# A change to a kernel

A Trainium2 kernel in Tile. Each change is traced through the code before it is run; then its result is given, and at the end why.

## The inputs

From the reference program:

~~~python
D_MODEL = 1024
BATCH = 1
SEQ = 1024
DEPTH = 2
CHUNK = 64
N_AB = (DEPTH + 1) // 2
N_C = DEPTH // 2
RMS_EPS = 1e-6
RG_WIDTH = D_MODEL
RG_BLOCKS = 16
RG_BLOCK = RG_WIDTH // RG_BLOCKS
RG_CONV = 4
RG_C = 8.0
HG_HEADS = 8
HG_DK = D_MODEL // HG_HEADS
HG_DV = D_MODEL // HG_HEADS
HG_KW = HG_HEADS * HG_DK
HG_VW = HG_HEADS * HG_DV
AB_SPLITS = (RG_WIDTH, RG_WIDTH, HG_KW, HG_KW, HG_VW, HG_VW)
AB_IN = sum(AB_SPLITS)
AB_OUT = RG_WIDTH + HG_VW
RW_HEAD = 64
RW_HEADS = D_MODEL // RW_HEAD
RW_WIDTH = RW_HEADS * RW_HEAD
RW_DECAY_LORA = 64
RW_AAA_LORA = 64
RW_GN_EPS = 64e-5
kernel_name = "hybrid_rglru_hgrn2_rwkv7_trunk"
_first_inputs = setup_inputs
_narrow_inputs = setup_inputs
~~~

The reference program's inputs, by name, type and shape:

~~~text
x: float32 [1, 1024, 1024]
pre_norm: float32 [2, 1024]
post_norm: float32 [2, 1024]
ab_w_in: float32 [1, 1024, 6144]
ab_w_out: float32 [1, 2048, 1024]
rg_conv_w: float32 [1, 4, 1024]
rg_conv_b: float32 [1, 1024]
rg_w_a: float32 [1, 16, 64, 64]
rg_b_a: float32 [1, 1024]
rg_w_x: float32 [1, 16, 64, 64]
rg_b_x: float32 [1, 1024]
rg_lambda: float32 [1, 1024]
hg_lower_bounds: float32 [3, 1024]
hg_out_norm: float32 [1, 128]
rw_mu: float32 [1, 6, 1024]
rw_w_in: float32 [1, 4, 1024, 1024]
rw_w_out: float32 [1, 1024, 1024]
rw_w0: float32 [1, 1024]
rw_w1: float32 [1, 1024, 64]
rw_w2: float32 [1, 64, 1024]
rw_a0: float32 [1, 1024]
rw_a1: float32 [1, 1024, 64]
rw_a2: float32 [1, 64, 1024]
rw_k_k: float32 [1, 1024]
rw_k_a: float32 [1, 1024]
rw_r_k: float32 [1, 16, 64]
rw_ln_w: float32 [1, 1024]
rw_ln_b: float32 [1, 1024]
~~~

## The kernel

This version passes the check below. Parts that the changes do not touch are left out, as marked.

~~~python
from contextlib import ExitStack
import concourse.bass as bass
import concourse.tile as tile
from concourse import mybir
from concourse.masks import make_identity
F32 = mybir.dt.float32
F32R = mybir.dt.float32r
U8 = mybir.dt.uint8
AF = mybir.ActivationFunctionType
ALU = mybir.AluOpType
AX = mybir.AxisListType
PSUM = bass.MemoryType.PSUM
DRAM = bass.MemoryType.DRAM
P = 128
S = 1024
D = 1024
KT = D // P
HALF = 512
EPS = 1e-6
GN_EPS = 64e-5
KAPPA = 0.6065306597126334
VECS = ["pre0", "pre1", "cw0", "cw1", "cw2", "cw3", "cb", "ba", "bx", "lam", "lb0", "lb1", "lb2",
        "mu0", "mu1", "mu2", "mu3", "mu4", "mu5", "w0", "a0", "kk", "ka", "rk"]
VIDX = {n: i * KT for i, n in enumerate(VECS)}
NV = len(VECS) * KT
class Steps:
    def __init__(self, gen, parts):
        self.gen, self.parts = gen, parts
    def __next__(self):
        return next(self.gen)
class Net:
    def __init__(self, tc, ctx, a, out):
        self.tc, self.nc, self.ctx, self.a, self.out = tc, tc.nc, ctx, a, out
        self.const = ctx.enter_context(tc.tile_pool(name="const", bufs=1))
        self.dram = ctx.enter_context(tc.tile_pool(name="dram", bufs=1, space=DRAM))
        self.psx = ExitStack()
        self.psd = self.psx.enter_context(self.pool("psd", 4, space=PSUM))
        self.pss = self.psx.enter_context(self.pool("pss", 4, space=PSUM))
        self.dps = lambda: self.psd.tile([P, HALF], F32, name="mm")
        self.consts()
        self.mgd = self.dram.tile([2 * KT, P, S], F32, name="mgd")
        self.x1d = self.dram.tile([S, D], F32, name="x1d")
# ... lines 43 to 47 left out
        self.u1ctx = ExitStack()
# ... lines 49 to 59 left out
    def pool(self, name, bufs, **kw):
        return self.tc.tile_pool(name=name, bufs=bufs, reuse_waits="tile", **kw)
    def consts(self):
        nc, c = self.nc, self.const
        self.ident = c.tile([P, P], F32, name="ident")
        make_identity(nc, self.ident)
        self.vec = c.tile([P, NV], F32, name="vec")
        nc.sync.dma_start(out=self.vec, in_=self.a["vec"])
        self.mhalf = c.tile([P, 64], F32, name="mhalf")
        nc.vector.memset(self.mhalf, -0.5)
        self.gnorm = c.tile([P, 1], F32, name="gnorm")
        nc.sync.dma_start(out=self.gnorm, in_=self.a["gnorm"])
    def v(self, name, e):
        i = VIDX[name] + e
        return self.vec[:, i:i + 1]
    def mask_from(self, pool, tmp, name, shape, conds):
# ... lines 76 to 79 left out
        m = tmp.tile([P, n], F32, name="mask_f")
# ... lines 81 to 87 left out
        u = pool.tile([P, n], U8, name=name)
        nc.vector.tensor_copy(u, m)
        return u
    def weights(self, cx, name, units, bufs):
        self.wp = cx.enter_context(self.pool(name, bufs))
        self.order, self.ahead = list(units), None
    def load_unit(self):
        nc, i = self.nc, self.order.pop(0)
        parts = []
        for h in range(2):
            w = self.wp.tile([P, 1024], F32, name="w", bufs=2)
            nc.gpsimd.dma_start(out=w, in_=self.a["W"][i, :, h * 1024:(h + 1) * 1024])
            hi = self.wp.tile([P, 1024], F32R, name="wh")
            nc.scalar.copy(hi, w)
            lo = self.wp.tile([P, 1024], F32R, name="wl")
            nc.gpsimd.tensor_sub(lo, w, hi.bitcast(F32))
            parts.append((hi, lo))
        return parts
    def unit(self):
        w = self.ahead or self.load_unit()
        self.ahead = self.load_unit() if self.order else None
        return w
    def split(self, x, hi, lo, eng=None):
        self.nc.scalar.copy(hi, x)
        (eng or self.nc.vector).tensor_sub(lo, x, hi.bitcast(F32))
    def dense_t2(self, w, e, uh, ul, th):
        nc = self.nc
        ps = self.psd.tile([P, HALF], F32, name="mm")
# ... lines 116 to 125 left out
    def dense_t(self, *args):
        g = self.dense_t2(*args)
        try:
            while True:
                next(g)
        except StopIteration as e:
            return e.value
    def dense_n(self, w, uh, ul, tt):
        nc = self.nc
        ps = self.dps()[:, 0:256]
        sl = slice(tt % 4 * P, (tt % 4 + 1) * P)
        for k in range(KT):
            a, b = uh[tt // 4][k][:, sl], ul[tt // 4][k][:, sl]
            c = slice(k % 4 * 256, (k % 4 + 1) * 256)
            h, l = w[k // 4][0][:, c], w[k // 4][1][:, c]
            nc.tensor.matmul(ps, lhsT=a, rhs=h, start=(k == 0), stop=False)
            nc.tensor.matmul(ps, lhsT=a, rhs=l, start=False, stop=False)
            nc.tensor.matmul(ps, lhsT=b, rhs=h, start=False, stop=(k == KT - 1))
        return ps
    def rstd(self, pool, ss, n, scale, eps):
        nc = self.nc
        r = pool.tile([P, n], F32, name="rstd")
        nc.gpsimd.tensor_scalar(r, ss, scale, eps, ALU.mult, ALU.add)
        nc.gpsimd.tensor_tensor(r, r, self.mhalf[:, 0:n], ALU.pow)
        return r
    def rstd2(self, pool, ss, n, scale, eps):
        nc = self.nc
        v, r, t = (pool.tile([P, n], F32, name=f"{k}{n}") for k in ("rv", "rr", "rt"))
        nc.vector.tensor_scalar(v, ss, scale, eps, ALU.mult, ALU.add)
        nc.scalar.activation(r, v, AF.Sqrt)
        nc.vector.reciprocal(r, r)
        nc.vector.tensor_mul(t, r, r)
        nc.vector.scalar_tensor_tensor(t, t, -0.5, v, ALU.mult, ALU.mult)
        nc.vector.scalar_tensor_tensor(r, t, 1.5, r, ALU.add, ALU.mult)
        return r
    def norm_rows(self, pool, x, sq):
        nc = self.nc
        ss = pool.tile([P, 1], F32, name="ss")
        nc.scalar.activation(sq, x, AF.Square, accum_out=ss)
        return self.rstd(pool, ss, 1, 1.0 / D, EPS)
    def layer0(self):
        tc, nc, a = self.tc, self.nc, self.a
        with ExitStack() as cx:
# ... lines 169 to 171 left out
            u3 = lambda n: [up.tile([P, KT, HALF], F32R, name=n) for _ in range(2)]
            uh3, ul3 = u3("uh"), u3("ul")
            uh, ul = ([[t[:, k, :] for k in range(KT)] for t in u] for u in (uh3, ul3))
            with ExitStack() as c2:
                xp = c2.enter_context(self.pool("xp", 3))
                gain = xp.tile([P, D], F32, name="gain", bufs=1)
                for tt in range(8):
                    x = xp.tile([P, D], F32, name="x")
# ... lines 180 to 182 left out
                    sq = xp.tile([P, D], F32, name="sq", bufs=2)
# ... lines 184 to 186 left out
                    for kh in range(2):
                        ps = self.pss.tile([P, 4, P], F32, name="sm")
# ... lines 189 to 197 left out
    def hgrn(self, cx, uh, ul):
# ... lines 199 to 203 left out
        lb = c.tile([P, KT], F32, name="lb")
        olb = c.tile([P, KT], F32, name="olb")
        e = [c.tile([P, KT], F32, name=f"lbe{i}") for i in range(3)]
        l = [self.vec[:, VIDX[f"lb{i}"]:VIDX[f"lb{i}"] + KT] for i in range(3)]
        mx = c.tile([P, KT], F32, name="lbm")
# ... lines 209 to 220 left out
        for b in (1, 2, 4, 8, 16):
# ... lines 222 to 224 left out
            lev[b] = c.tile([P, 256], U8, name=f"m_l{b}")
# ... lines 226 to 228 left out
        def dense():
            for j in range(4):
                VG = []
                for name in ("V", "G"):
                    w = self.unit()
                    VG.append([big.tile([P, 4, 256], F32, name=name) for _ in range(2)])
                    for tt in range(8):
# ... lines 236 to 239 left out
                        else:
                            sg = hp.tile([P, 256], F32, name="sg")
# ... lines 242 to 247 left out
                for th in range(2):
                    tr = []
                    for hd in range(2):
                        hh = 2 * j + hd
                        pq = yield from self.dense_t2(wq, hd, uh, ul, th)
                        sg = hp.tile([P, HALF], F32, name="sgq")
                        nc.scalar.activation(sg, pq, AF.Sigmoid)
                        Q = hp.tile([P, HALF], F32, name="Q", bufs=4)
                        nc.vector.tensor_mul(Q, pq, sg)
                        pf = yield from self.dense_t2(wf, hd, uh, ul, th)
                        F = hp.tile([P, HALF], F32, name="F", bufs=4)
                        nc.scalar.activation(F, pf, AF.Sigmoid)
                        nc.vector.tensor_scalar(F, F, olb[:, hh:hh + 1], lb[:, hh:hh + 1], ALU.mult, ALU.add)
                        K = hp.tile([P, HALF], F32, name="K", bufs=4)
# ... lines 262 to 266 left out
        for _ in dense():
# ... lines 268 to 272 left out
    def advance(gens):
        try:
            next(gens[0])
        except StopIteration:
            gens.pop(0)
    def hgrn_half(self, hp, stp, th, tr, st, diag, lev):
        nc = self.nc
        ST, tot = [], []
        for Q, F, K, V, G, row in tr:
            S_ = hp.tile([P, 4, P], F32, name="ST", bufs=4)
            nc.gpsimd.memset(S_, 0.0)
            ps = self.pss.tile([P, 4, P], F32, name="sm")
# ... lines 285 to 292 left out
        for b in (1, 2, 4, 8, 16, 32, 64):
            n = 64 // b
            for i, (Q, F, K, V, G, row) in enumerate(tr):
                Qv = Q.rearrange("p (c n two b) -> p c n two b", c=4, two=2, b=b)
                ps = self.pss.tile([P, 4, 64], F32, name="sm")
# ... lines 298 to 317 left out
            for i, (Q, F, K, V, G, row) in enumerate(tr):
                N = 4 * n
# ... lines 320 to 326 left out
                nt = hp.tile([P, N], F32, name=f"tot{b}")
# ... lines 328 to 330 left out
        for i, (Q, F, K, V, G, row) in enumerate(tr):
            ps = self.pss.tile([P, 4, P], F32, name="sm")
            for c in range(4):
                nc.tensor.transpose(ps[:, c, :], K[:, c * P:(c + 1) * P], self.ident)
            KN = hp.tile([P, 4, P], F32, name="KN")
            nc.scalar.copy(KN, ps)
            pz = self.pss.tile([P, 4, P], F32, name="sm")
            for c in range(4):
                nc.tensor.matmul(pz[:, c, :], lhsT=KN[:, c, :], rhs=V[:, c, :], start=True, stop=True)
            po = self.pss.tile([P, 4, P], F32, name="sm")
            s = st[i]
            for c in range(4):
# ... lines 343 to 345 left out
                ns = stp.tile([P, P], F32, name=f"st{i}")
# ... lines 347 to 353 left out
            sq = hp.tile([P, 4, P], F32, name="sqo")
            nc.scalar.activation(sq, po, AF.Square)
            ms = hp.tile([P, 4], F32, name="ms")
            nc.vector.tensor_reduce(ms, sq, AX.X, ALU.add)
            r = self.rstd(hp, ms, 4, 1.0 / P, EPS)
            OG = sq
# ... lines 360 to 362 left out
            ps = self.pss.tile([P, 4, P], F32, name="sm")
            for c in range(4):
                nc.tensor.transpose(ps[:, c, :], OG[:, c, :], self.ident)
            M = hp.tile([P, HALF], F32, name="sgq")
            nc.scalar.mul(M, ps.rearrange("p c t -> p (c t)"), self.gnorm)
            nc.sync.dma_start(out=self.mgd[row, :, th * HALF:(th + 1) * HALF], in_=M)
    def rglru(self, cx, uh, ul):
# ... lines 370 to 372 left out
        t = [sp.tile([P, KT], F32, name=f"sp{i}") for i in range(4)]
# ... lines 374 to 386 left out
        cneg = c.tile([P, KT], F32, name="cneg")
        cpos = c.tile([P, KT], F32, name="cpos")
# ... lines 389 to 392 left out
        for nm in ("rg_w_a", "rg_w_x"):
            w = sp.tile([P, KT, P], F32, name="bd_" + nm)
# ... lines 395 to 400 left out
        for j in range(4):
# ... lines 402 to 404 left out
            for e2 in range(2):
                e = 2 * j + e2
                XP = rp.tile([P, 4 + S], F32, name="XP", bufs=2)
                nc.gpsimd.memset(XP[:, 0:4], 0.0)
                for th in range(2):
                    ps = self.dense_t(wx, e2, uh, ul, th)
                    nc.scalar.copy(XP[:, 4 + th * HALF:4 + (th + 1) * HALF], ps)
                    xc = rp.tile([P, HALF], F32, name="xc")
# ... lines 413 to 419 left out
                    for i, bn in ((0, "ba"), (1, "bx")):
                        ps = self.pss.tile([P, HALF], F32, name="sm")
                        nc.tensor.matmul(ps, lhsT=bd[i][:, e, :], rhs=xc, start=True, stop=True)
                        gt = rp.tile([P, HALF], F32, name=f"gate{i}")
# ... lines 424 to 427 left out
            for e2 in range(2):
                for th in range(2):
                    ps = self.dense_t(wg, e2, uh, ul, th)
                    sg = rp.tile([P, HALF], F32, name="sgr")
# ... lines 432 to 435 left out
            for e, th, xc, gr, gi in inst:
                T = rp.tile([P, HALF], F32, name="T")
                nc.scalar.activation(T, gr, AF.Tanh, scale=cpos[:, e:e + 1])
                nc.scalar.activation(gr, gr, AF.Exp, scale=cneg[:, e:e + 1])
                a2 = rp.tile([P, HALF], F32, name="a2")
# ... lines 441 to 445 left out
            for (e, th, xc, gr, gi), T, sg in zip(inst, Ws, gs):
                nc.scalar.activation(T, T, AF.Sqrt)
                nc.vector.tensor_mul(xc, xc, T)
                H = rp.tile([P, HALF], F32, name="H", bufs=2)
# ... lines 450 to 454 left out
    def out0(self, cx):
        tc, nc, a = self.tc, self.nc, self.a
        up = self.u1pool
        self.ut = [up.tile([P, 1 + S], F32, name="ut") for _ in range(KT)]
# ... lines 459 to 462 left out
        mp = cx.enter_context(self.pool("mg", 16))
        rp = cx.enter_context(self.pool("rows", 1))
        self.mt = rp
        post = rp.tile([P, D], F32, name="post", bufs=1)
        nc.sync.dma_start(out=post, in_=a["rows"][0:1, :].broadcast_to([P, D]))
        for th in range(2):
            mh, ml = {}, {}
            for kg in order:
                for k4 in range(4):
                    k = kg * 4 + k4
                    m = mp.tile([P, HALF], F32, name="m", bufs=2)
                    nc.sync.dma_start(out=m, in_=self.mgd[k, :, th * HALF:(th + 1) * HALF])
                    mh[k] = mp.tile([P, HALF], F32R, name="mh")
                    ml[k] = mp.tile([P, HALF], F32R, name="ml")
                    self.split(m, mh[k], ml[k])
            Y = [rp.tile([P, D], F32, name="Y", bufs=4) for _ in range(4)]
            for dh in range(2):
                ps = [self.psd.tile([P, HALF], F32, name="mm") for _ in range(4)]
# ... lines 481 to 494 left out
            for t4 in range(4):
                tt = th * 4 + t4
                y = Y[t4]
                x = rp.tile([P, D], F32, name="xr")
                nc.sync.dma_start(out=x, in_=a["x"][tt * P:(tt + 1) * P, :])
                sq = rp.tile([P, D], F32, name="sq1")
# ... lines 501 to 506 left out
            for k in range(KT):
                ps = self.pss.tile([P, HALF], F32, name="sm")
# ... lines 509 to 514 left out
    def mix(self, p, k, th, out):
        nc = self.nc
        o = 1 + th * HALF
        u, sh = self.ut[k][:, o:o + HALF], self.ut[k][:, o - 1:o - 1 + HALF]
        nc.scalar.mul(out, u, self.omu[:, p * KT + k:p * KT + k + 1])
        nc.vector.scalar_tensor_tensor(out, sh, self.v(f"mu{p}", k), out, ALU.mult, ALU.add)
    def mix_parts(self, mp, p, th, eng=None):
        parts = [], []
        def steps():
            for k in range(KT):
                for x, n in zip(parts, "hl"):
                    x.append(mp.tile([P, HALF], F32R, name=f"x{n}{th}"))
                m = self.mt.tile([P, HALF], F32, name="mix", bufs=2)
                self.mix(p, k, th, m)
                self.split(m, parts[0][k], parts[1][k], eng)
                yield
        return Steps(steps(), parts)
    def mixes(self, mp, p, th, eng=None):
        hi = [mp.tile([P, HALF], F32R, name=f"xh{th}") for _ in range(KT)]
        lo = [mp.tile([P, HALF], F32R, name=f"xl{th}") for _ in range(KT)]
        for k in range(KT):
            m = self.mt.tile([P, HALF], F32, name="mix", bufs=2)
            self.mix(p, k, th, m)
            self.split(m, hi[k], lo[k], eng)
        return hi, lo
    def layer1_consts(self):
        nc, c = self.nc, self.const
        self.egc = c.tile([P, 16, KT], F32, name="egc")
        self.bon = c.tile([P, 8, 2, KT], F32, name="bon")
        self.omu = c.tile([P, 6 * KT], F32, name="omu")
# ... lines 545 to 547 left out
        self.hw0, self.ha0, self.hka, self.omka = (c.tile([P, KT], F32, name=n) for n in ("hw0", "ha0", "hka", "omka"))
# ... lines 549 to 552 left out
    def layer1_proj(self):
        tc, nc, a = self.tc, self.nc, self.a
        dt = lambda n, s: self.dram.tile(s, F32, name=n)
# ... lines 556 to 564 left out
        both = lambda x, y: ((x[0], y[0]), (x[1], y[1]))
        with ExitStack() as cx:
            self.weights(cx, "wp2", range(32, 48), 4)
            mp = cx.enter_context(self.pool("mx", KT))
            with ExitStack() as c2:
                lp = c2.enter_context(self.pool("lora", 1))
                l2 = lp.tile([P, D], F32, name="l2")
                nc.sync.dma_start(out=l2, in_=a["lora2"])
                LT = lp.tile([P, S], F32, name="LT")
                with ExitStack() as c3:
                    self.mt = c3.enter_context(self.pool("mt", 2))
                    l1 = self.mt.tile([P, KT, P], F32, name="l1", bufs=1)
                    nc.sync.dma_start(out=l1, in_=a["lora1"])
                    hi, lo = both(self.rmix, self.mixes(mp, 0, 1))
                    def receptance(w, j, th):
                        for e2 in range(2):
                            ps = self.dense_t(w, e2, hi, lo, th)
                            o = self.mt.tile([P, HALF], F32, name="r")
                            nc.scalar.copy(o, ps)
                            nc.sync.dma_start(out=self.rd[2 * j + e2, :, th * HALF:(th + 1) * HALF], in_=o)
# ... lines 585 to 589 left out
                    for th in range(2):
                        sl = slice(th * HALF, (th + 1) * HALF)
                        ps = [self.pss.tile([P, HALF], F32, name="sm") for _ in range(2)]
                        for k in range(KT):
                            for i in range(2):
                                r = slice(i * 64, (i + 1) * 64)
                                m = self.mt.tile([P, HALF], F32, name="mix")
# ... lines 597 to 608 left out
                with ExitStack() as c3:
                    kp = c3.enter_context(self.pool("kp", 2))
                    self.sel = kp.tile([P, 2], F32, name="sel", bufs=1)
                    nc.vector.memset(self.sel, 0.0)
                    nc.vector.memset(self.sel[0:64, 0:1], 1.0)
                    nc.vector.memset(self.sel[64:128, 1:2], 1.0)
                    rks = kp.tile([P, KT, 2], F32, name="rks", bufs=1)
# ... lines 616 to 619 left out
                    cst = kp.tile([P, 8, 64], F32, name="cst", bufs=1)
                    nc.gpsimd.memset(cst, 1.0)
                    nc.gpsimd.memset(cst[:, :, 0:1], 0.0)
                    self.rks, self.cst, self.LT, self.l2 = rks, cst, LT, l2
                    self.psd = c3.enter_context(self.pool("psd2", 3, space=PSUM))
                    self.pss = c3.enter_context(self.pool("pss2", 2, space=PSUM))
                    run = []
                    advance = lambda: [g for g in run if next(g, True) is None]
                    order = [(j, th) for j in range(2) for th in range(2)] + [(2, 0), (3, 0), (2, 1), (3, 1)]
                    w, self.mt, self.vgb = {}, kp, 2
                    v0, v1 = (self.mix_parts(mp, 2, th, nc.gpsimd) for th in range(2))
                    for j, th in order:
                        if j not in w:
                            w[j] = self.unit()
                        for e2 in range(2):
                            e = 2 * j + e2
                            pk = self.dense_t(w[j], e2, hi, lo, th)
                            R = kp.tile([P, HALF], F32, name="R", bufs=3)
                            nc.sync.dma_start(out=R, in_=self.rd[e, :, th * HALF:(th + 1) * HALF])
                            run.append(self.prep(kp, e, th, pk, R))
                            run = advance()
                            if j > 1 and th == 1:
                                next(v0), next(v0)
                    vh, vl = both(v0.parts, v1.parts)
                    vw = self.unit()
                    for tt in range(4):
                        run = advance()
                        self.vpiece(vw, vh, vl, 0, tt)
                        next(v1), next(v1)
            self.chain_phase(cx, mp, vh, vl, vw)
    def vpiece(self, w, hi, lo, j, tt):
        nc = self.nc
        ps = self.dense_n(w, hi, lo, tt)
        rs, cs = slice(tt * P, (tt + 1) * P), slice(j * 256, (j + 1) * 256)
        vo = self.mt.tile([P, 2, 256], F32, name="vg", bufs=self.vgb)
        o, vb = vo[:, 0], vo[:, 1]
        nc.scalar.copy(o, ps)
        for g in range(4):
            gs = slice(g * 64, (g + 1) * 64)
            nc.scalar.mul(vb[:, gs], ps[:, gs], self.bon[:, tt, j // 2, (j % 2) * 4 + g:(j % 2) * 4 + g + 1])
        nc.sync.dma_start(out=self.vd[rs, :, cs], in_=vo)
    def gpiece(self, w, hi, lo, j, tt):
        nc = self.nc
        ps = self.dense_n(w, hi, lo, tt)
        rs, cs = slice(tt * P, (tt + 1) * P), slice(j * 256, (j + 1) * 256)
        o = self.mt.tile([P, 2, 256], F32, name="vg", bufs=self.vgb)[:, 0]
        nc.scalar.activation(o, ps, AF.Sigmoid)
        nc.vector.tensor_mul(o, ps, o)
        nc.sync.dma_start(out=self.gd[rs, cs], in_=o)
    def chain_phase(self, cx, mp, hi, lo, w):
        nc, a = self.nc, self.a
        both = lambda x, y: ((x[0], y[0]), (x[1], y[1]))
        self.mp = mp
        self.psb = cx.enter_context(self.pool("psb", 1, space=PSUM))
        self.nd = 0
        def dps():
            self.nd += 1
            return self.bank("pd" if self.nd % 2 else "pe")
        self.dps = dps
        self.big = big = cx.enter_context(self.pool("cb", 1))
        self.cc = [cx.enter_context(self.pool("cc0", 1))]
        self.mt, self.vgb = cx.enter_context(self.pool("mt2", 2)), 3
        ivx = ExitStack()
        self.iv = ivx.enter_context(self.pool("iv", 2))
        self.invert_consts()
        self.merges = []
        self.solves = [self.solve_pairs(i) for i in (0, 2, 4, 6)]
        self.SV, self.YTc, self.G, self.Y, self.yd = {}, {}, {}, {}, self.dram.tile([16, P, HALF], F32, name="yd")
        for j in range(4):
            w = self.unit() if j else w
            for tt in range(0 if j else 4, 8):
                self.vpiece(w, hi, lo, j, tt)
                self.background(5)
                if j == 3 and tt == 4:
                    g0 = self.mixes(mp, 3, 0, nc.gpsimd)
        g1 = self.mixes(mp, 3, 1, nc.gpsimd)
        self.u1ctx.close()
        self.cc.append(cx.enter_context(self.pool("cc1", 1, side="right")))
        hi, lo = both(g0, g1)
        self.chain_consts()
        self.values(0)
        nc.gpsimd.memset(self.SV[0][0:64, 0], 0.0)
        nc.gpsimd.memset(self.SV[0][64:128, 1], 0.0)
        for _ in self.gram(0):
            pass
        self.dps = lambda: self.bank("po")
        def gates():
            for j in range(4):
                w = self.unit()
                for tt in range(8):
                    self.gpiece(w, hi, lo, j, tt)
                    yield
        def output():
            for tt in range(8):
                yield from self.project(tt)
        self.fill = gates()
        for ch in range(16):
            if ch == 8:
                while self.solves or self.merges:
                    self.background(8)
                ivx.close()
                self.gp = cx.enter_context(self.pool("gp", 2))
                self.output_consts()
                self.W = {}
            if ch == 9:
                self.turn(0)
                self.turn(1)
                self.fill = output()
            if ch + 1 < 16:
                self.values(ch + 1)
                gr = self.gram(ch + 1)
            else:
                gr = iter(())
            for i, _ in enumerate(self.chain(ch)):
                self.background(6)
                next(gr, None)
                if ch > 0:
                    next(self.fill, None)
                if ch == 8 and i < 2:
                    self.norm(i)
                if ch == 8 or ch == 9 and i < 2:
                    self.output_weight(ch - 8, i) if ch == 8 else (self.output_weight(1, 2 * i), self.output_weight(1, 2 * i + 1))
            for _ in gr:
                pass
        self.norm(15)
        self.turn(15)
        for _ in self.fill:
            pass
    def background(self, n):
        for _ in range(n):
            if not self.solves:
                break
            if next(self.solves[0], True) is not None:
                self.solves.pop(0)
        for g in self.merges[:2]:
            if next(g, True) is not None:
                self.merges.remove(g)
    def solve_pairs(self, i):
        for _ in zip(self.invert(i), self.invert(i + 1)):
            yield
        self.merges += [self.merge(ch) for ch in range(2 * i, 2 * i + 4)]
    def output_weight(self, dh, i):
        nc = self.nc
        w = self.wp.tile([P, 1024], F32, name="w", bufs=2)
        nc.gpsimd.dma_start(out=w, in_=self.a["W"][48 + i // 2 * 2 + dh, :, i % 2 * 1024:(i % 2 + 1) * 1024])
        for q in range(2):
            hi = self.mp.tile([P, HALF], F32R, name=f"xh{dh}")
            lo = self.mp.tile([P, HALF], F32R, name=f"xl{dh}")
            self.split(w[:, q * HALF:(q + 1) * HALF], hi, lo, nc.gpsimd)
            self.W[2 * i + q, dh] = hi, lo
    def prep(self, kp, e, th, pk, R):
        nc = self.nc
# ... lines 772 to 775 left out
        t = lambda n, **kw: kp.tile([P, HALF], F32, name=n, **kw)
        c3 = lambda x: x.rearrange("p (c t) -> p c t", t=64)
        pw = self.pss.tile([P, HALF], F32, name="l")
        nc.tensor.matmul(pw, lhsT=l2[0:64, es], rhs=LT[0:64, sl], start=True, stop=True)
        pa = self.pss.tile([P, HALF], F32, name="l")
        nc.tensor.matmul(pa, lhsT=l2[64:128, es], rhs=LT[64:128, sl], start=True, stop=True)
        KK, SQ = t("KK"), t("SQ")
        nc.scalar.activation(SQ, pk, AF.Square, scale=self.v("kk", e))
        SG, IC = t("SG"), t("IC", bufs=3)
# ... lines 785 to 787 left out
        pn = self.pss.tile([P, 4, 2], F32, name="n", bufs=1)
        for q in range(4):
            nc.tensor.matmul(pn[:, q, :], lhsT=SQ[:, q * P:(q + 1) * P], rhs=self.sel, start=True, stop=True)
        KP = t("KP")
        nc.scalar.activation(KP, IC, AF.Identity, scale=self.hka[:, e:e + 1], bias=self.omka[:, e:e + 1])
        GC = t("GC", bufs=3)
# ... lines 794 to 796 left out
        rn = kp.tile([P, 4, 2], F32, name="rn")
        nc.vector.tensor_scalar(rn, pn, 1e-24, None, ALU.max)
        nc.vector.reciprocal(rn, rn)
        E1 = kp.tile([P, 8, 65], F32, name="E1")
# ... lines 801 to 805 left out
        pr = self.pss.tile([P, HALF], F32, name="n", bufs=1)
        for q in range(4):
            for h in range(2):
                nc.tensor.matmul(pr[64 * h:64 * h + 64, q * P:(q + 1) * P],
                                 lhsT=rn[:, q, h:h + 1].broadcast_to([P, 64]), rhs=self.ident, start=True, stop=True)
        nc.vector.scalar_tensor_tensor(IC, IC, 1.0, KK, ALU.add, ALU.mult)
        BT = IC
        nc.vector.scalar_tensor_tensor(BT, IC, 0.5, E2, ALU.mult, ALU.mult)
        AR = kp.tile([P, 8, P], F32, name="AR", bufs=2)
        nc.vector.tensor_mul(AR[:, :, 64:128], c3(R), E1[:, :, 1:65])
        RK = R
# ... lines 817 to 823 left out
        ps = self.pss.tile([P, 8, 64], F32, name="s")
# ... lines 825 to 828 left out
        pb = self.pss.tile([P, 4, 2], F32, name="s")
        for q in range(4):
            nc.tensor.matmul(pb[:, q, :], lhsT=RK[:, q * P:(q + 1) * P], rhs=rks[:, e, :], start=True, stop=True)
        nc.vector.tensor_copy(self.bon[:, th * 4:(th + 1) * 4, :, e], pb)
        AB = kp.tile([P, 8, 64], F32, name="AB")
        nc.scalar.copy(AB, ps)
        nc.sync.dma_start(out=self.ard[cs, :, e, :].rearrange("c p t -> p c t"), in_=AR)
        for x, o in ((BT, (0, 64)), (KTt, (64, 0))):
# ... lines 837 to 846 left out
    def invert_consts(self):
        nc, iv = self.nc, self.iv
        self.YT = [iv.tile([P, KT, 64], F32, name=f"YT{i}", bufs=1) for i in range(2)]
        for t in self.YT:
            nc.gpsimd.memset(t, 0.0)
        self.YI = iv.tile([P, 8, 48], F32, name="YI", bufs=1)
        nc.gpsimd.memset(self.YI, 0.0)
        for d in range(2):
            for r in range(8):
                nc.gpsimd.memset(self.YI[64 * d:64 * d + 64, r, 8 * d + r:48:32], 1.0)
    def invert(self, cp):
        nc, iv = self.nc, self.iv
        BL = iv.tile([P, 1024], F32, name="BL")
        for d in range(2):
# ... lines 861 to 863 left out
        YP = iv.tile([P, 8, 48], F32, name="YP")
        nc.gpsimd.tensor_copy(YP, self.YI)
        PR = iv.tile([P, 512], F32, name="PR")
        def fv(t, off, dims):
            return bass.AP(t.tensor, t.offset + off, [list(t.ap[0])] + dims)
        yield
        def solve(yo, nk, ao):
            for i in range(1, 16):
                n = i + 1
                kd = [[16, nk]] if nk > 1 else []
                k0 = [[0, nk]] if nk > 1 else []
                pr = fv(PR, 0, ([[8 * n, nk]] if nk > 1 else []) + [[n, 8], [1, n]])
                nc.vector.tensor_mul(pr, fv(YP, yo, kd + [[48, 8], [1, n]]),
                                     fv(BL, ao + i, k0 + [[0, 8], [32, n]]))
                yield
                nc.vector.tensor_reduce(fv(YP, yo + i, kd + [[48, 8]]), pr, AX.X, ALU.add)
                yield
        yield from solve(0, 1, 0)
        for q in range(4):
# ... lines 883 to 885 left out
            yield
            nc.vector.tensor_reduce(YP[:, 2 * q:2 * q + 2, 16:32], pr, AX.X, ALU.add)
            yield
        yield from solve(16, 2, 528)
# ... lines 890 to 892 left out
    def merge(self, ch):
        nc, iv, cp = self.nc, self.iv, ch // 2
        YT = self.YT[ch % 2]
        for i in range(2):
            for h in range(2):
                m = ch % 2 * 32 + i * 16 + h * 8
                xv = self.xb[cp, m:m + 8].rearrange("e r t -> r e t")
                o = 64 * h + 32 * i
                nc.sync.dma_start(out=YT[o:o + 16, :, 32 * i:32 * i + 32], in_=xv[:, :, 0:32])
                nc.sync.dma_start(out=YT[o + 16:o + 32, :, 32 * i + 16:32 * i + 32], in_=xv[:, :, 32:48])
        A12 = iv.tile([P, KT, 32], F32, name="A12", bufs=2)
        for h in range(2):
            nc.sync.dma_start(out=A12[64 * h:64 * h + 32], in_=self.a12d[ch, h])
        for _ in range(3):
            yield
        X1 = iv.tile([P, KT, 32], F32, name="X1", bufs=2)
        F = A12
        nc.vector.transpose(X1.rearrange("p e t -> p (e t)"), YT[:, :, 0:32])
        yield
        ps = self.bank("pi").rearrange("p (e t) -> p e t", t=64)
        for e in range(KT):
            for h in range(2):
                r, r2 = slice(64 * h, 64 * h + 32), slice(64 * h + 32, 64 * h + 64)
                nc.tensor.matmul(ps[r2, e, 0:32], lhsT=A12[r, e, :], rhs=X1[r, e, :], start=True, stop=True)
        for h in range(2):
            r2 = slice(64 * h + 32, 64 * h + 64)
            nc.scalar.copy(F[r2], ps[r2, :, 0:32])
        yield
        ps = self.bank("pi").rearrange("p (e t) -> p e t", t=64)
        for e in range(KT):
            for h in range(2):
                r, r2 = slice(64 * h, 64 * h + 32), slice(64 * h + 32, 64 * h + 64)
                nc.tensor.matmul(ps[r, e, 0:32], lhsT=F[r2, e, :], rhs=YT[r2, e, 32:64], start=True, stop=True)
        for h in range(2):
            r = slice(64 * h, 64 * h + 32)
            nc.scalar.copy(YT[r, :, 32:64], ps[r, :, 0:32])
        nc.sync.dma_start(out=self.ytd[ch], in_=YT.rearrange("p e t -> p (e t)"))
    def chain_consts(self):
        nc, big = self.nc, self.big
        gm = big.tile([P, P], F32, name="gm")
        for lo_, base in ((0, 0), (64, 64)):
            m = big.tile([P, P], F32, name="mask_g")
            mv = m.rearrange("p (a b) -> p a b", b=64)
            nc.gpsimd.memset(m, 1.0)
            nc.gpsimd.affine_select(out=mv, in_=mv, pattern=[[1, 2], [1, 64]], compare_op=ALU.is_ge, fill=0.0,
                                    base=base - 1, channel_multiplier=-1)
            nc.vector.tensor_copy(gm[lo_:lo_ + 64, :], m[lo_:lo_ + 64, :])
        self.gm = gm
    def output_consts(self):
        nc, a = self.nc, self.a
        rows = []
        for i in range(2):
            r = self.gp.tile([P, HALF], F32, name=f"ln{i}", bufs=1)
            for h in range(2):
                nc.sync.dma_start(out=r[64 * h:64 * h + 64], in_=a["ln"][i, h:h + 1, :].broadcast_to([64, HALF]))
            rows.append(r)
        self.lnw, self.lnb = rows
        self.post = self.gp.tile([P, D], F32, name="post1", bufs=1)
        nc.sync.dma_start(out=self.post, in_=a["rows"][1:2, :].broadcast_to([P, D]))
    BANKS = {"pg": ("g", 2), "pt": ("t", 1), "pq": ("t", 1), "pi": ("t", 1), "pc": ("c", 2), "py": ("y", 1),
             "po": ("o", 2), "pd": ("o", 2), "pe": ("g", 2)}
    def bank(self, name):
        tag, n = self.BANKS[name]
        return self.psb.tile([P, HALF], F32, name=name, tag=tag, bufs=n)
    def values(self, ch):
        nc = self.nc
        SV = self.SV[ch] = self.cc[ch % 2].tile([P, 2, KT, 64], F32, name="SV")
        for h in range(2):
            o = 64 - 64 * h
            nc.sync.dma_start(out=SV[o:o + 64, h].rearrange("p e v -> p (e v)"),
                              in_=self.vd[ch * 64:(ch + 1) * 64, 0, h * HALF:(h + 1) * HALF])
        YT = self.YTc[ch] = self.cc[ch % 2].tile([P, KT, 64], F32, name="YTc")
        nc.sync.dma_start(out=YT.rearrange("p e t -> p (e t)"), in_=self.ytd[ch])
    def gram(self, ch):
        nc = self.nc
        GM = self.cc[ch % 2].tile([P, 2, KT, P], F32, name="GM")
        for h in range(2):
            hs = slice(64 * h, 64 * h + 64)
            nc.sync.dma_start(out=GM[hs, h], in_=self.ard[ch, hs])
        BK = self.big.tile([P, KT, P], F32, name="BK")
        nc.sync.dma_start(out=BK, in_=self.bkd[ch])
        RB = self.cc[ch % 2].tile([P, KT, 64], F32, name="RB")
        bc = lambda x, n: x.rearrange("p (o t) -> p o t", o=1).broadcast_to([n, 4, x.shape[-1]])
        yield
        for eg in range(2):
            ps = [self.bank("pg").rearrange("p (q t) -> p q t", t=P) for _ in range(2)]
            for q in range(4):
                for h in range(2):
                    hs = slice(64 * h, 64 * h + 64)
                    nc.tensor.matmul(ps[h][:, q, :], lhsT=BK[hs, eg * 4 + q, :], rhs=GM[hs, h, eg * 4 + q, :],
                                     start=True, stop=True)
            for h in range(2):
                es = slice(eg * 4, eg * 4 + 4)
                b, k = slice(64 * h, 64 * h + 64), slice(64 - 64 * h, 128 - 64 * h)
                nc.vector.tensor_mul(GM[k, h, es, :], ps[h][k], bc(self.gm[k, :], 64))
                nc.vector.tensor_mul(RB[b, es, :], ps[h][b, :, 64:128], bc(self.gm[b, 64:128], 64))
            yield
        BS = self.big.tile([P, KT, P], F32, name="BS")
        eg_ = self.egc[:, ch, :].rearrange("p (e o) -> p e o", o=1).broadcast_to([P, KT, P])
        nc.gpsimd.tensor_mul(BS, BK, eg_)
        NK = self.cc[ch % 2].tile([P, KT, P], F32, name="NK")
        for eg in range(2):
            ps = self.bank("pt").rearrange("p (q t) -> p q t", t=P)
            for q in range(4):
                nc.tensor.transpose(ps[:, q, :], BS[:, eg * 4 + q, :], self.ident)
            nc.scalar.copy(NK[:, eg * 4:eg * 4 + 4, :], ps)
        self.G[ch] = GM, RB, NK
    def chain(self, ch):
        nc = self.nc
        GM, RB, NK = self.G.pop(ch)
        SV, YT = self.SV.pop(ch), self.YTc.pop(ch)
        H = [slice(0, 64), slice(64, 128)]
        eh = [(e, h) for e in range(KT) for h in range(2)]
        pv = lambda ps: ps.rearrange("p (e v) -> p e v", v=64)
        ps = pv(self.bank("pc"))
        for e, h in eh:
            nc.tensor.matmul(ps[H[h], e, :], lhsT=GM[:, h, e, 0:64], rhs=SV[:, h, e, :], start=True, stop=True)
        B = self.cc[ch % 2].tile([P, KT, 64], F32, name="B")
        nc.scalar.copy(B, ps)
        py = pv(self.bank("py"))
        for e, h in eh:
            nc.tensor.matmul(py[H[h], e, :], lhsT=GM[:, h, e, 64:128], rhs=SV[:, h, e, :], start=(e == 0), stop=False,
                             skip_group_check=True)
        if ch < 15:
            se = self.cc[ch % 2].tile([P, KT, 64], F32, name="se")
            for h in range(2):
                eg = self.egc[H[h], ch, :].rearrange("p (e o) -> p e o", o=1).broadcast_to([64, KT, 64])
                nc.gpsimd.tensor_mul(se[H[h]], SV[H[h], h], eg)
        yield
        ps = pv(self.bank("pc"))
        for e, h in eh:
            nc.tensor.matmul(ps[H[h], e, :], lhsT=YT[H[h], e, :], rhs=B[H[h], e, :], start=True, stop=True)
        for h in range(2):
            (nc.scalar.copy if h else nc.vector.tensor_copy)(SV[H[h], h], ps[H[h]])
        yield
        if ch < 15:
            ps = pv(self.bank("pc"))
            for e, h in eh:
                nc.tensor.matmul(ps[H[h], e, :], lhsT=NK[:, e, H[h]], rhs=SV[:, h, e, :], start=True, stop=True)
            for h in range(2):
                nc.vector.tensor_add(self.SV[ch + 1][H[h], h], ps[H[h]], se[H[h]])
        yield
        for e, h in eh:
            nc.tensor.matmul(py[H[h], e, :], lhsT=RB[H[h], e, :], rhs=SV[H[h], h, e, :], start=False, stop=(e == KT - 1),
                             skip_group_check=True)
        y = self.cc[ch % 2].tile([P, HALF], F32, name="B")
        nc.scalar.copy(y, py.rearrange("p e v -> p (e v)"))
        nc.sync.dma_start(out=self.yd[ch], in_=y)
        yield
    def norm(self, ch):
        nc, gp = self.nc, self.gp
        g3 = lambda x: x.rearrange("p (g v) -> p g v", v=64)
        bc = lambda x: x.rearrange("p (g o) -> p g o", o=1).broadcast_to([P, KT, 64])
        y = gp.tile([P, HALF], F32, name="yn")
        nc.sync.dma_start(out=y, in_=self.yd[ch])
        V = gp.tile([P, HALF], F32, name="V1")
        G = gp.tile([P, HALF], F32, name="G1")
        for h in range(2):
            hs = slice(64 * h, 64 * h + 64)
            src = (slice(ch * 64, (ch + 1) * 64), slice(h * HALF, (h + 1) * HALF))
            nc.sync.dma_start(out=V[hs], in_=self.vd[src[0], 1, src[1]])
            nc.sync.dma_start(out=G[hs], in_=self.gd[src])
        nc.gpsimd.tensor_add(V, V, self.lnb)
        nc.gpsimd.tensor_mul(V, V, G)
        nc.gpsimd.tensor_mul(G, G, self.lnw)
        m = gp.tile([P, KT], F32, name="m8")
        nc.vector.tensor_reduce(m, g3(y), AX.X, ALU.add)
        nc.vector.tensor_scalar(m, m, 1.0 / 64, None, ALU.mult)
        nc.vector.tensor_sub(g3(y), g3(y), bc(m))
        sq = gp.tile([P, HALF], F32, name="sq2", bufs=1)
        nc.scalar.activation(sq, y, AF.Square)
        va = gp.tile([P, KT], F32, name="va")
        nc.vector.tensor_reduce(va, g3(sq), AX.X, ALU.add)
        r = self.rstd2(gp, va, KT, 1.0 / 64, GN_EPS)
        nc.gpsimd.tensor_mul(g3(G), g3(G), bc(r))
        nc.vector.tensor_mul(y, y, G)
        nc.vector.tensor_add(y, y, V)
        self.Y[ch] = y
    def turn(self, ch):
        nc, y, p = self.nc, self.Y.pop(ch), ch % 2
        if p == 0:
            self.yh = self.wp.tile([P, KT, P], F32R, name="yh", tag="wh")
            self.yl = self.wp.tile([P, KT, P], F32R, name="yl", tag="wl")
        ps = self.bank("pq")
        for q in range(4):
            nc.tensor.transpose(ps[:, q * P:(q + 1) * P], y[:, q * P:(q + 1) * P], self.ident)
        T = slice(64 * p, 64 * p + 64)
        self.split(ps.rearrange("p (k t) -> p k t", t=64), self.yh[:, :, T], self.yl[:, :, T])
    def project(self, tt):
        nc, gp = self.nc, self.gp
        sl = slice(tt * P, (tt + 1) * P)
        yh, yl = self.yh, self.yl
        ss = gp.tile([P, 2], F32, name="ss2")
        o = self.wp.tile([P, D], F32, name="o", tag="wh")
        x1 = self.wp.tile([P, D], F32, name="x1", tag="wl")
        nc.sync.dma_start(out=x1, in_=self.x1d[sl, :])
        for dh in range(2):
            ds = slice(dh * HALF, (dh + 1) * HALF)
            po = self.bank("po")
            for k in range(KT):
                h, l = self.W[k, dh]
                nc.tensor.matmul(po, lhsT=yh[:, k, :], rhs=h, start=(k == 0), stop=False)
                nc.tensor.matmul(po, lhsT=yh[:, k, :], rhs=l, start=False, stop=False)
                nc.tensor.matmul(po, lhsT=yl[:, k, :], rhs=h, start=False, stop=(k == KT - 1))
                if k == 3:
                    if tt < 7 and (tt, dh) != (6, 1):
                        self.norm(2 * tt + 2 + dh)
                    yield
            nc.scalar.copy(o[:, ds], po)
            sq = gp.tile([P, HALF], F32, name="sq2", bufs=1)
            nc.scalar.activation(sq, o[:, ds], AF.Square, accum_out=ss[:, dh:dh + 1])
            if dh == 0:
                yield
        s1 = gp.tile([P, 1], F32, name="s1")
        nc.vector.tensor_add(s1, ss[:, 0:1], ss[:, 1:2])
        r = self.rstd2(gp, s1, 1, 1.0 / D, EPS)
        nc.vector.scalar_tensor_tensor(o, o, r, self.post, ALU.mult, ALU.mult)
        nc.vector.tensor_add(x1, x1, o)
        nc.sync.dma_start(out=self.out[sl, :], in_=x1)
        if tt < 7:
            self.turn(2 * tt + 2)
            if tt < 6:
                self.turn(2 * tt + 3)
        yield
def pack(inputs):
# ... lines 1118 to 1122 left out
    vg = rw[2:].reshape(2, D, KT, 2, 64).transpose(0, 1, 3, 2, 4).reshape(2, D, D)
# ... lines 1124 to 1127 left out
    W = np.concatenate([w_in, w_out0, rw, w_out1], axis=0)
# ... lines 1129 to 1145 left out
def kernel(**inputs):
# ... lines 1147 to 1151 left out
    for name, arr in packed.items():
        arrays["in_" + name] = arr
        aps[name] = nc.dram_tensor("in_" + name, arr.shape, mybir.dt.from_np(arr.dtype), kind="ExternalInput").ap()
    out = nc.dram_tensor("out_0", (S, D), F32, kind="ExternalOutput").ap()
# ... lines 1156 to 1161 left out
~~~

## The check

Each version is built for the chip and then run in the instruction-level simulator with its race detector on. The run must end, and the outputs must be finite and agree with the reference within bounds. A version can fail by a data race, a semaphore race, a deadlock, NaN or inf, wrong values, a read of memory that it has not written, or a refusal by the build. The simulator fills memory that was never written with NaN and refuses most reads of bytes that still belong to an earlier tile. Tile gives a tile its slot at its first write; tiles of one tag take their slots in the order in which the code first writes them, while other ready work may be reordered; a deadlock over slots is found when the kernel is built.

## Change 1, to the kernel above

~~~diff
--- before.py
+++ after.py
@@ -641,11 +641,13 @@
                             if j > 1 and th == 1:
                                 next(v0), next(v0)
                     vh, vl = both(v0.parts, v1.parts)
-                    vw = self.unit()
-                    for tt in range(4):
+                    vw = []
+                    for i in range(8):
+                        if i % 4 == 0:
+                            vw.append(self.unit())
                         run = advance()
-                        self.vpiece(vw, vh, vl, 0, tt)
-                        next(v1), next(v1)
+                        self.vpiece(vw[-1], vh, vl, i // 4, i % 4)
+                        next(v1)
             self.chain_phase(cx, mp, vh, vl, vw)
     def vpiece(self, w, hi, lo, j, tt):
         nc = self.nc
@@ -686,10 +688,10 @@
         self.solves = [self.solve_pairs(i) for i in (0, 2, 4, 6)]
         self.SV, self.YTc, self.G, self.Y, self.yd = {}, {}, {}, {}, self.dram.tile([16, P, HALF], F32, name="yd")
         for j in range(4):
-            w = self.unit() if j else w
-            for tt in range(0 if j else 4, 8):
-                self.vpiece(w, hi, lo, j, tt)
-                self.background(5)
+            u = w[j] if j < 2 else self.unit()
+            for tt in range(4 if j < 2 else 0, 8):
+                self.vpiece(u, hi, lo, j, tt)
+                self.background(4)
                 if j == 3 and tt == 4:
                     g0 = self.mixes(mp, 3, 0, nc.gpsimd)
         g1 = self.mixes(mp, 3, 1, nc.gpsimd)
@@ -829,7 +831,7 @@
         pb = self.pss.tile([P, 4, 2], F32, name="s")
         for q in range(4):
             nc.tensor.matmul(pb[:, q, :], lhsT=RK[:, q * P:(q + 1) * P], rhs=rks[:, e, :], start=True, stop=True)
-        nc.vector.tensor_copy(self.bon[:, th * 4:(th + 1) * 4, :, e], pb)
+        nc.scalar.copy(self.bon[:, th * 4:(th + 1) * 4, :, e], pb)
         AB = kp.tile([P, 8, 64], F32, name="AB")
         nc.scalar.copy(AB, ps)
         nc.sync.dma_start(out=self.ard[cs, :, e, :].rearrange("c p t -> p c t"), in_=AR)
~~~

### Trace

1. The diff by hunk.
 - (a) `layer1_proj`: `vw` becomes a list of two units. Eight pieces run (j=0 and j=1, tt 0..3) with eight `advance()` and eight `next(v1)`. Touches tags `w`, `wh`, `wl`, `vg`, `mix`, `xh1`, `xl1`, the `mm` banks and `bon`.
 - (b) `chain_phase`: j=0 and j=1 run tt 4..7, j=2 and j=3 run tt 0..7, and `background(5)` becomes `background(4)`. Touches the banks `pd`/`pe` and the timing of `solves` and `merges`.
 - (c) `prep`: the copy of `pb` into `bon` moves from Vector to Scalar.

2. Hunk (c). `pb` is an fp32 PSUM tile [P, 4, 2], and the target is an fp32 SBUF slice of the same shape. The Trainium skill's PSUM page lets ScalarE read PSUM. The operand is legal, and its semaphores are generated from the tile accesses.

3. Hunk (a), `next(v1)`. Previously 4 trips gave two steps each, which is 8; now 8 trips give one each. `steps()` loops over KT = 8, so eight `xh1`/`xl1` pairs exist after i = 7. Pieces with tt < 4 index `uh[0]`, which is v0. Its eight steps come from four (j, th=1, e2) trips of two. The count balances.

4. Is `bon` written before the j=1 pieces? `vpiece` reads `bon[:, tt, 0, 4+g]`, so e = 4..7 for th = 0. The latest of those is `prep` for e=7, th=0, created at (3,0). It gets one advance there, four during (2,1) and (3,1), and five by i = 4, so ten in all. In the passing code the last `prep` (e=7, th=1) got 1 + 4 = 5 advances before `run` was dropped. Its yields are left out, but its stores are needed, so five suffice and ten cover it.

5. Can the weight slots lock? `wh` has 4 slots. At i = 0 V0 is current and V1 ahead. At i = 4 `unit()` returns V1 and loads V2, whose `wh` needs V0's slots. V0 is still read by `vpiece(u, ..., 0, 4..7)` later in the code. Those reads need v1, `pd`/`pe`, `vg` in `mt2` and `bon`; none needs V2. No other first write of `wh` stands between them, and ready work may be scheduled ahead of the blocked copy. The passing K phase has the same shape: at (3,0) V0 is loaded while unit 2 is still read at (2,1). No cycle is found. At j=2 V3 takes V1's slots, whose last reads precede it.

6. Unit count. V0 and V1 are taken in `layer1_proj`, V2 and V3 at j = 2 and 3, and the gates then take four. The order matches `range(32, 48)`. Each (j, tt) pair of the V product is still produced once: 8 early, then 4 + 4 + 8 + 8 = 24.

7. Hunk (b) changes how much background work is emitted before the chain. Previously there were 4 + 8 + 8 + 8 = 28 calls of 5, or 140 solve steps. Now there are 24 calls of 4, or 96. Is `ytd[ch]` still written before `values(ch)` reads it? `values` holds `nc.sync.dma_start(out=YT..., in_=self.ytd[ch])`, and the printed writer is the last line of `merge(ch)`.

8. Length of a solve. The printed yields of `invert` are 1 at the start, 15·2 = 30 in the first `solve`, 2 in each of four q trips = 8, and 30 in the second `solve`, so at least 69. Lines 890 to 892 are left out. `zip` stops when the first generator ends, so a final yield there is likely for the second generator's tail to run. The solve therefore ends at next 70 or later, probably 71. Hidden yields could only make it later.

9. Length of a merge. It yields three times in `for _ in range(3)`, once after the transpose and once after copying F: 5 yields. The sixth `next` emits the `ytd[ch]` DMA. `background` steps only `self.merges[:2]`, once per call.

10. New timeline. Call 17 reaches step 68; call 18 covers steps 69..72, so the first solve ends inside it and `merges` becomes ch 0..3. Call 18 gives merges 0 and 1 their first step, and call 23 their sixth, writing `ytd[0]` and `ytd[1]`. Call 24 gives merges 2 and 3 their first step. `values(0)` is covered, and so is `values(1)` at the start of ch = 0.

11. ch = 0. `chain(0)` yields four times (after `se`, after the SV copies, after the state update, after the `yd` store), so `background(6)` runs four times. Merges 2 and 3 receive steps 2, 3, 4 and 5. Neither has had its sixth.

12. ch = 1. Before any background call, the loop runs `self.values(ch + 1)`, which is `values(2)`, reading `ytd[2]`. `merge(2)` emits that store only in the first `background(6)` of this trip, after the read. Dependencies follow the order of the code, so the later write is held behind the read rather than the read behind the write. The slice has no printed writer before that read.

13. Does the same count clear the old schedule? At five steps a call, step 71 lies in call 15. Merges 0 and 1 finish at call 20, merges 2 and 3 at call 26 of 28. `ytd[2]` was written before the chain began, so the counting agrees with a passing base and the change removes that margin.

14. A middle trip. `merge(3)` finishes in the first background call of ch = 1, and `values(3)` comes at the start of ch = 2, so ch 3 is in time. The fault sits at ch 2 whatever the later chunks do. If the solve had more hidden yields, ch 0 or ch 1 would be late as well.

15. Weighing. Weight slots, `bon`, v1 and the Scalar copy close. The early read of `ytd[2]` is fixed by emission order, so every schedule meets it. It loads never-written DRAM into `YTc`, which the third product of `chain(2)` would use; any NaN there follows from that read. The definition of `ytd` lies in left-out lines, but the printed code shows no earlier fill. The forecast is a read of unwritten memory, with NaN as its possible visible form.

Verdict before the run: it reads memory that it has not written, or goes out of bounds (chance of passing: 6 in 100).

### Result

The version produced NaN or inf.

~~~text
NonfiniteError: ytd_8339 has 65536 nan elements, 100%
~~~

## Trying a fix

Step 12 found this fault: `values(2)` loads `ytd[2]` before `merge(2)` emits its store. The message's 65536 NaN elements in `ytd_8339`, 100%, equal one chunk of 128 × 8 × 64. Fewer calls made `background(4)` too slow; `background(6)` restores the budget, 144 steps against 140.

~~~diff
--- before.py
+++ after.py
@@ -692,5 +692,5 @@
             for tt in range(4 if j < 2 else 0, 8):
                 self.vpiece(u, hi, lo, j, tt)
-                self.background(4)
+                self.background(6)
                 if j == 3 and tt == 4:
                     g0 = self.mixes(mp, 3, 0, nc.gpsimd)
~~~

With about 71 steps a solve, the first ends in call 12; merges 0 and 1 store by call 17, merges 2 and 3 by call 23 of 24, before the chain. Merges 4 to 7 finish by call 35, in ch 2, and 8 to 11 by call 47, in ch 5; the drain at ch 8 finishes the rest. Left-out yields and a race hidden behind the NaN remain as risks, but the earlier version already emitted 140 steps. Chance of passing: 88 in 100.

The patched version passed the check.

The pass confirms that the larger step count brings `ytd[2]` in time; the patched version was not run on a chip. It cures the fault by pace alone and gives up the smaller background budget. On the same count `background(5)` would also do, storing chunk 2 in ch 0. The 71 steps rest on left-out lines. `values(ch)` still has no check that the store was emitted. No hunk was tested alone. On the same count merges 12 and 13 finish before the drain, at call 53 in ch 7, so the drain at ch 8 finishes only merges 14 and 15.

## Why change 1 failed

The deciding rule is emission order, from the code: a later write cannot supply an earlier read. `values(ch)` does not check that `merge(ch)` has emitted its store, so only pace protected the earlier kernel's loads of chunks 0 to 8; the drain at ch 8 precedes the later loads. On the same count the failing version is late for `ytd[4]` too. A chip would be harmed as well, since it would load old DRAM bytes as the inverse (not run).

The trace in hindsight. The forecast was right, by the real cause; steps 10 to 12 decided it. Step 14 is false in "If the solve had more hidden yields, ch 0 or ch 1 would be late as well": a solve ending by next 76 lies in call 19, merges 0 and 1 finish in call 24, and both chunks are in time; lateness starts at 77. Steps 8 and 10 guessed a total of 70 or 71 over left-out lines. The failing result settles that a whole `ytd` slice was read unwritten, not its index. The patched version changed only the pace and passed, which supports the count, and step 5's slot argument with it.

To carry over. When a change alters how many or how large the calls are that step background generators, count the steps to each generator's store and compare them with the point where the consumer's load of the same DRAM slice is emitted, chunk by chunk.
